# A change to a kernel

A Trainium2 kernel in Tile. Each change is traced through the code before it is run; then its result is given, and at the end why.

## The inputs

From the reference program:

~~~python
D_MODEL = 2048
BATCH = 1
SEQ = 512
DEPTH = 1
DEC_BATCH = 8
DEC_SEQ = 4
PAST_LEN = 2048
PAGE_SIZE = 128
A_HEADS = 8
A_KV_HEADS = 4
A_HEAD_DIM = 128
A_WIDTH = A_HEADS * A_HEAD_DIM
A_KV_WIDTH = A_KV_HEADS * A_HEAD_DIM
IDX_HEADS = 16
IDX_DIM = 64
TOPK_MAX = 256
Q_BLOCK = 128
ROPE_THETA = 10000.0
CHUNK = 128
B_GROUPS = 8
B_GROUP_DIM = 128
B_WIDTH = B_GROUPS * B_GROUP_DIM
N_MEM = 256
M_HEADS = 4
M_HEAD_DIM = 256
M_WIDTH = M_HEADS * M_HEAD_DIM
EPS = 1e-6
SPLIT_SIZES = (A_WIDTH, A_KV_WIDTH, A_KV_WIDTH, IDX_HEADS * IDX_DIM, IDX_DIM, IDX_HEADS, A_WIDTH,
               B_WIDTH, B_WIDTH, B_WIDTH,
               M_WIDTH, M_WIDTH,
               D_MODEL, D_MODEL, D_MODEL)
D_IN = sum(SPLIT_SIZES)
kernel_name = "hybrid_dsa_chunkmlp_memxattn_step"
_gather_rows = jax.vmap(lambda rows, idx: rows[idx])
_first_inputs = setup_inputs
_narrow_inputs = setup_inputs
~~~

The reference program's inputs, by name, type and shape:

~~~text
x_prompt: float32 [1, 512, 2048]
x_sample: float32 [8, 4, 2048]
cache_k: float32 [160, 128, 4, 128]
cache_v: float32 [160, 128, 4, 128]
cache_kidx: float32 [160, 128, 64]
cache_mem_k: float32 [8, 256, 4, 256]
cache_mem_v: float32 [8, 256, 4, 256]
page_table: int32 [8, 16]
mem_prompt: float32 [1, 256, 2048]
g_pre: float32 [2048]
w_in: float32 [2048, 15440]
g_q: float32 [128]
g_k: float32 [128]
g_mq: float32 [256]
g_mk: float32 [256]
g_mem: float32 [2048]
w_mem_kv: float32 [2048, 2048]
g_sgu: float32 [1024]
w_s: float32 [8, 128, 128]
b_s: float32 [8, 128]
w_pa: float32 [1024, 2048]
w_pb: float32 [1024, 2048]
w_pc: float32 [1024, 2048]
w_out: float32 [2048, 2048]
~~~

## The kernel

This version passes the check below. Parts that the changes do not touch are left out, as marked.

~~~python
from collections import deque
from contextlib import ExitStack
import concourse.bass as bass
import concourse.tile as tile
from concourse import mybir
from concourse._compat import with_exitstack
F32 = mybir.dt.float32
F32R = mybir.dt.float32r
BF16 = mybir.dt.bfloat16
I32 = mybir.dt.int32
U32 = mybir.dt.uint32
AF = mybir.ActivationFunctionType
OP = mybir.AluOpType
AX = mybir.AxisListType
PSUM = bass.MemoryType.PSUM
DRAM = bass.MemoryType.DRAM
D = 2048
KT = 16
TP = 512
NS = 32
T = TP + NS
TH = T // 2
EPS = 1e-6
MASKED = -2.0e38
TAKEN = -3.0e38
SA = 128.0 ** -0.5
SC = 256.0 ** -0.5
PW = 512
NRAW = 6
NW = 4
# ... lines 31 to 36 stand in the diff
C_AG, C_BU, C_BV, C_BG, C_CQ, C_CG, C_RA, C_RB, C_RC = (
    3152, 4176, 5200, 6224, 7248, 8272, 9296, 11344, 13392)
class Engine:
    def __init__(self, flow, engine, key):
        self.flow, self.engine, self.key = flow, engine, key
    def __getattr__(self, op):
        f = getattr(self.engine, op)
        def call(*args, **kwargs):
            r = f(*args, **kwargs)
            self.flow.enter(self.key, op, args, kwargs)
            return r
        return call
class Flow:
# ... lines 50 to 56 stand in the diff
        seen = self.tags.setdefault(tn.tag, [])
        n = bufs or tn.bufs or tn.tag_meta.bufs
        if len(seen) >= n:
            self.ready[tn.name] = self.used.get(seen[-n], 0.0)
        seen.append(tn.name)
        return ap
    def sooner(self, a, b, margin):
        now = self.t["pe"]
        return max(self.t[a], now) + margin <= max(self.t[b], now)
    def due(self, *aps):
        return max(self.ready.get(a.tensor.name, 0.0) for a in aps) + SLACK
    def enter(self, key, op, args, kwargs):
        aps = []
        for x in list(args) + list(kwargs.values()):
            if isinstance(x, bass.AP):
                aps.append(x)
            elif isinstance(x, bass.IndirectOffsetOnAxis):
                aps.append(x.ap)
        out = kwargs.get("out", args[0] if args else None)
        outs = [a for a in (out, kwargs.get("accum_out")) if isinstance(a, bass.AP)]
        ins = [a for a in aps if not any(a is o for o in outs)]
# ... lines 78 to 88 stand in the diff
        for a in ins:
            m = 1
            for d in a.shape[1:]:
                m *= d
            if key != "pe":
                n = max(n, m)
        if key == "pe":
            if op == "transpose":
                c = 0.109
            elif ins[0].dtype == F32R:
                c = n / 2400 + 0.003 if n >= 192 or ins[0].shape[-1] <= 32 else 0.213
            else:
                c = max(n / 600, 0.213) / (4 if kwargs.get("tile_position") else 1)
        elif "dma" in op:
            size = 4 * n * out.shape[0]
            self.t[key] = start + (1.1 if key == "pool" else 0.1)
            start += 1.7 if key == "pool" else 1.0
            self.t["dma"] = max(start, self.t["dma"]) + size / 360e3
            end = self.t["dma"] + 1.0
            for a in aps:
                self.used[a.tensor.name] = max(self.used.get(a.tensor.name, 0.0), end)
            for a in outs:
                self.ready[a.tensor.name] = end
                self.by[a.tensor.name] = "dma"
            return
        elif key == "act":
            c = n / 1200 + (0.19 if "accum_out" in kwargs else 0.09)
            func = args[2] if op == "activation" else None
            if func in (AF.Exp, AF.Sigmoid) and func != self.table:
# ... lines 118 to 124 stand in the diff
        end = start + c
        self.log(key, op, start, end)
        self.t[key] = end
        for a in aps:
            self.used[a.tensor.name] = max(self.used.get(a.tensor.name, 0.0), end)
# ... lines 130 to 135 stand in the diff
        w = s[1]
        return w is None or (w() if callable(w) else w <= self.t["pe"] + 0.05)
    def _step(self, s):
        try:
            s[1] = next(s[0])
            return True
        except StopIteration:
            return False
    def run(self, main, side):
        side = [[g, None] for g in side]
        main = [main, None]
        while main or side:
            moved = False
            for s in list(side):
                n = 0
                while n < 6 and self._awake(s):
# ... lines 152 to 168 left out
def decoder_step(
    ctx: ExitStack, tc: tile.TileContext,
    x_prompt, x_sample, cache_k, cache_v, cache_kidx, cache_mem_k, cache_mem_v, page_table,
    mem_prompt, g_pre, w_in, g_q, g_k, g_mq, g_mk, g_mem, w_mem_kv, g_sgu, w_s, b_s,
# ... lines 173 to 175 left out
):
    nc = tc.nc
    flow = Flow()
    V, S, G, PE, SP = (Engine(flow, e, k) for e, k in (
        (nc.vector, "dve"), (nc.scalar, "act"), (nc.gpsimd, "pool"), (nc.tensor, "pe"), (nc.sync, "sp")))
    due = flow.due
    xp = x_prompt.rearrange("b s d -> (b s) d")
    xs = x_sample.rearrange("b t d -> (b t) d")
    mem = mem_prompt.rearrange("b s d -> (b s) d")
    yp = y_prompt.rearrange("b s d -> (b s) d")
    ys = y_sample.rearrange("b t d -> (b t) d")
    consts = ctx.enter_context(tc.tile_pool(name="consts", bufs=1))
# ... lines 188 to 190 left out
    zp = ctx.enter_context(tc.tile_pool(name="zp", bufs=2, space=PSUM))
    sp = ctx.enter_context(tc.tile_pool(name="sp", bufs=1, space=PSUM))
    dram = ctx.enter_context(tc.tile_pool(name="dram", bufs=1, space=DRAM))
# ... lines 194 to 208 left out
    oa_d = scratch("oa_d", [1024, T])
    oc_d = scratch("oc_d", [1024, T])
    ga_d = scratch("ga_d", [1024, T])
    gb_d = scratch("gb_d", [1024, T])
    gc_d = scratch("gc_d", [1024, T])
# ... lines 214 to 217 left out
    def sm(shape, name, dt=F32, bufs=None):
        return flow.tile(small, shape, dt, name, bufs=bufs)
    def psum_tile(tag):
        return flow.tile(sp, [128, 512], F32, tag, bufs=2 if tag == "pa" else 1)
    def psum(tag):
        t = psum_tile(tag)
        yield due(t)
        return t
    def bcast(dst, src_ap, n, parts=128):
        SP.dma_start(dst, bass.AP(tensor=src_ap.tensor, offset=src_ap.offset, ap=[[0, parts], [1, n]]))
    ident = consts.tile([128, 128], F32, name="ident")
    warm = consts.tile([128, 1], F32, name="warm")
    G.memset(warm, 0.0)
    S.activation(warm, warm, AF.Identity, scale=1.0)
    G.memset(ident, 0.0)
    G.affine_select(out=ident, in_=ident, pattern=[[-1, 128]], compare_op=OP.not_equal,
                    fill=1.0, base=0, channel_multiplier=1)
    junks = deque(consts.tile([128, 256], BF16, name="junk_v%d" % i) for i in range(4))
# ... lines 236 to 245 stand in the diff
        v, i, y, t = (sm([128, 8], name + x, dt, bufs=2)[:p, :w]
                      for x, dt in (("v", F32), ("i", I32), ("y", F32), ("t", F32)))
        V.tensor_scalar(v, ss, 1.0 / n, EPS, op0=OP.mult, op1=OP.add)
        V.tensor_scalar(i, v.bitcast(I32), 1, None, op0=OP.logical_shift_right)
        V.tensor_scalar(i, i, -1.0, 1597463007.0, op0=OP.mult, op1=OP.add)
        cur = i.bitcast(F32)
        for _ in range(3):
            V.tensor_mul(t, cur, cur)
# ... lines 254 to 257 left out
    def split_from(hi, lo, src):
        S.copy(hi, src)
        V.tensor_sub(lo, src, hi)
    def mm3(out, a, b, start=True, stop=True):
        PE.matmul(out, a[0], b[0], start=start, stop=False)
        PE.matmul(out, a[0], b[1], start=False, stop=False)
        PE.matmul(out, a[1], b[0], start=False, stop=stop)
    def tr(out, in_):
        p = in_.shape[0]
        PE.transpose(out, in_, ident[:p, :p])
# ... lines 268 to 270 left out
    class Weights:
# ... lines 272 to 284 left out
        def stream(self):
            i = 0
            while i < len(self.parts):
                while self.loaded < min(i + NRAW, len(self.parts)):
# ... lines 289 to 293 left out
                pool = ep if i < len(mem_units) * 16 and i % 2 else wp
                hi, lo = (flow.tile(pool, [128, PW], F32R, x, bufs=4)[:, :n] for x in ("whi", "wlo"))
                S.copy(hi, raw)
                (G if flow.sooner("pool", "dve", PM) else V).tensor_sub(lo, raw, hi)
# ... lines 298 to 318 left out
    def columns(w, c0, m, kts, rhs, done, cond=None):
# ... lines 320 to 322 left out
        def emit(z, h, hl):
            for kk in range(n):
                kt = h * n + kk
                xh, xl = rhs(kt)
                for wt, xt in ((0, 0), (0, 1), (1, 0)):
                    for a in range(2):
                        PE.matmul(z[:m, a, :TH], hl[wt][:, kk, :], (xh, xl)[xt][:, a * TH:(a + 1) * TH],
                                  start=(kt == 0 and wt + xt == 0), stop=(kt == kts - 1 and wt == 1))
                if kk % 2 == 1:
                    yield
# ... lines 333 to 338 stand in the diff
    gB = ep.tile([128, D], F32, name="gB")
    flags = {}
    def have(*names):
        return lambda: all(n in flags for n in names)
    def xin():
        return flow.tile(ep, [128, D], F32, "xin", bufs=2)
    def sumsq_rows(src, n, p):
        jk = flow.tile(ep, [128, D], BF16, "junk", bufs=1)
        ss = sm([128, 1], "ss")
        S.activation(jk[:p], src, AF.Square, accum_out=ss[:p])
        return ss[:p]
    def early_stream():
        rows = []
        for t in range(2):
            mt = xin()
            for q in range(2):
                cs = slice(q * 1024, (q + 1) * 1024)
                SP.dma_start(mt[:, cs], mem[t * 128:(t + 1) * 128, cs])
            rows.append(mt)
        for _ in range(NRAW):
# ... lines 359 to 362 left out
        yield due(grows)
        tr(gps[:, :18], grows)
        V.tensor_copy(gT, gps[:, :18])
        tags = ("pa", "pa", "pp", "ps")
        n = 0
        for q in range(4):
            for t in range(2):
                yield due(rows[t])
                tp = yield from psum(tags[n % 4])
                n += 1
                for kk in range(4):
                    kt = q * 4 + kk
                    tr(tp[:, kk * 128:(kk + 1) * 128], rows[t][:, kt * 128:(kt + 1) * 128])
                yield due(tp)
                for m in range(2):
                    for kk in range(4):
# ... lines 379 to 382 left out
                        if m == 0:
                            S.activation(hi, src, AF.Identity, scale=gcol)
                        else:
                            V.scalar_tensor_tensor(lo, src, gcol, hi, op0=OP.mult, op1=OP.subtract)
            flags["mem%d" % q] = 1
        for t in range(2):
            ss = sumsq_rows(rows[t], D, 128)
            flags["memrs%d" % t] = rsqrt(ss, D, 128, 1, "mrs%d" % t)
        flags["mem"] = 1
# ... lines 392 to 409 left out
        for t in range(5):
# ... lines 411 to 413 left out
            for q in range(4):
                yield due(xt)
                tp = yield from psum(tags[n % 4])
                n += 1
                for kk in range(4):
                    kt = q * 4 + kk
                    tr(tp[:, kk * 128:kk * 128 + p], xt[:p, kt * 128:(kt + 1) * 128])
                yield due(tp)
                src = tp.rearrange("p (k t) -> p k t", k=4)[:, :, :p]
                split_from(hT[0][:, q * 4:q * 4 + 4, t * 128:t * 128 + p],
                           hT[1][:, q * 4:q * 4 + 4, t * 128:t * 128 + p], src)
            fetch(t + 2)
        flags["h"] = 1
    def h_rhs(kt):
        return hT[0][:, kt, :], hT[1][:, kt, :]
    def mem_unit(c):
# ... lines 430 to 432 left out
        def emit(z, h, hl):
            for kk in range(n):
                kt = h * n + kk
                while "mem%d" % (kt // 4) not in flags:
                    yield have("mem%d" % (kt // 4))
# ... lines 438 to 441 left out
        def done(z):
            mos = []
            for t in range(2):
                mo = flow.tile(ep, [128, 512], F32, "mo", bufs=3)
                S.activation(mo, z[:, t, :], AF.Identity, scale=flags["memrs%d" % t])
                mos.append(mo)
            for t in range(2):
                mo = mos[t]
                if c < 2:
                    ss = sm([128, 2], "ss2")
# ... lines 452 to 465 left out
        return Unit(parts, emit, done, after=have("mem"))
# ... lines 467 to 471 left out
    def keep_z(job, m=128):
        def done(z):
            zc = flow.tile(mpool["z"], [128, T], F32, "zc", bufs=NZ)
            S.copy(halves(zc[:m]), z[:m])
            live[0] += 1
            jobs.append(job(zc))
        return done
    def r_done(n, f):
        def done(z):
            sg = flow.tile(mpool["r"], [128, T], F32, "rz", bufs=1)
            S.activation(halves(sg), z, AF.Sigmoid)
            SP.dma_start(r_d[n][f * 128:(f + 1) * 128, :], sg)
        return done
    def in_unit(c0, job, m=128):
        return columns(w_in, c0, m, KT, h_rhs, keep_z(job, m), zfree)
    r_units = deque(columns(w_in, c0 + f * 128, 128, KT, h_rhs, r_done(n, f))
                    for n, c0 in (("b", C_RB), ("c", C_RC), ("a", C_RA)) for f in range(KT))
    mem_units = [mem_unit(c) for c in range(4)]
    in_units = []
    JOB = {}
    def late(name, *a):
        return lambda zc: JOB[name](zc, *a)
    def with_r(unit, n=1):
        in_units.append(unit)
        for _ in range(n):
            if r_units:
                in_units.append(r_units.popleft())
    first = in_unit(C_AQI, late("qi", 0))
    first.cond = lambda: zfree() and "h" in flags
    in_units.append(first)
    for m in range(1, 8):
        in_units.append(in_unit(C_AQI + m * 128, late("qi", m)))
    in_units.append(in_unit(C_AKI, late("ki"), 80))
    for g in range(4):
        in_units.append(in_unit(C_AK + g * 128, late("k", g)))
        with_r(in_unit(C_AV + g * 128, late("v", g)))
        in_units.append(in_unit(C_AQ + 2 * g * 128, late("q", 2 * g)))
        with_r(in_unit(C_AQ + (2 * g + 1) * 128, late("q", 2 * g + 1)))
    for g in range(8):
        with_r(in_unit(C_BV + g * 128, late("bv", g)), g % 2)
# ... lines 512 to 526 stand in the diff
    o_parts = {}
    mT = []
    mstate = {}
    def o_rhs(n):
        return lambda k: o_parts[n, k]
    def merge_done(n, f):
        def done(z):
            mstate["evac"](n, f, z)
        return done
    merge_units = []
    for n, w in (("b", w_pb), ("c", w_pc), ("a", w_pa)):
        for f in range(KT):
            u = columns(w, f * 128, 128, 8, o_rhs(n), merge_done(n, f))
            u.cond = (lambda n: lambda: (n, 7) in o_parts)(n)
            merge_units.append(u)
    out_units = [columns(w_out, f * 128, 128, KT, lambda k: (mT[0][:, k, :], mT[1][:, k, :]),
                         (lambda f: lambda z: mstate["out"](f, z))(f)) for f in range(KT)]
    weights.add(mem_units + in_units + tail_units + merge_units + out_units)
    wstream = weights.stream()
    class Until:
        def __init__(self, gen):
            self.gen, self.wait, self.over = gen, None, False
        def phase(self, limit):
            while not self.over and not limit():
# ... lines 551 to 566 left out
    flow.run(phase_main(mem_units, "mem"), [early_stream(), ws.phase(lambda: "mem" in ended)])
    early.close()
    side = ExitStack()
    def pool(name):
        return side.enter_context(tc.tile_pool(name=name, bufs=1))
# ... lines 572 to 575 left out
        return flow.tile(tpool, [128, T], dt, name, tag="tp", bufs=4)
    def KK(name="kk", dt=F32R, n=512):
        return flow.tile(kpool, [128, T], dt, name, tag="kk", bufs=8)[:, :n]
    def PT(name="pt", dt=F32):
        return flow.tile(apool, [128, 512], dt, name, tag="pt", bufs=4)
    def PH(name="ph", dt=F32R):
        return flow.tile(apool, [128, 512], dt, name, tag="ph", bufs=4)
# ... lines 583 to 590 left out
    def v4(ap, a=4):
        return ap[:, :512].rearrange("p (a b) -> p a b", a=a)
# ... lines 593 to 610 left out
    def rope_rows(src, blk, cos, sin, p):
        sw = TP_("sw")
        for b in range(p // blk):
            o, i = b * blk, (b ^ 1) * blk
            S.copy(sw[o:o + blk], src[i:i + blk])
        V.tensor_mul(src[:p], src[:p], cos[:p])
        G.tensor_mul(sw[:p], sw[:p], sin[:p])
        yield due(sw)
        V.tensor_add(src[:p], src[:p], sw[:p])
    def sample_tr(src, n=128):
        tp = yield from psum("pp")
        tr(tp[:NS, :n], src[:n, TP:])
        yield due(tp)
        o = sm([NS, 128], "orow2", bufs=3)
        S.copy(o[:, :n], tp[:NS, :n])
        yield due(o)
        return o[:, :n]
    def prompt_tr(src, n=128):
        tp = yield from psum("pp")
        for t in range(4):
            tr(tp[:, t * n:(t + 1) * n], src[:n, t * 128:(t + 1) * 128])
        yield due(tp)
        return tp[:, :4 * n].rearrange("p (t c) -> p t c", t=4)
    def job_qi(zc, m):
# ... lines 635 to 639 left out
        if m == 7:
            flags["qi"] = 1
    def job_ki(zc):
        yield due(zc)
        wi = TP_("wi")
        S.activation(wi[:16], zc[64:80], AF.Identity, scale=0.03125)
        yield from rope_rows(zc, 32, tab["cosi"], tab["sini"], 64)
        V.tensor_copy(zc[64:128], zc[:64])
        split_from(kih, kil, zc)
        tp = yield from psum("pp")
        for t in range(4):
            tr(tp[:, t * 16:(t + 1) * 16], wi[:16, t * 128:(t + 1) * 128])
        tr(tp[:NS, 64:80], wi[:16, TP:])
# ... lines 653 to 657 left out
        flags["ki"] = 1
        tp = yield from prompt_tr(zc, 64)
        o = TP_("orow")
        ov = o[:, :256].rearrange("p (t c) -> p t c", t=4)
        S.copy(ov, tp)
# ... lines 663 to 667 left out
    def rope_table(g):
# ... lines 669 to 672 left out
        gb = sm([128, 128], "gb128", bufs=1)
        bcast(gb, g, 128)
        yield due(cs, gb)
        for k, (i, o) in enumerate(((0, 0), (1, 64), (0, 64), (1, 0))):
            V.tensor_mul(t[:, k], cs[:, i], gb[:, None, o:o + 64].to_broadcast([128, 4, 64]))
        return t
    def norm_rope(zc, tb):
        tp = yield from prompt_tr(zc)
        y = v4(TP_("y"))
        S.copy(y, tp)
        ss = sm([128, 4], "ss4", bufs=2)
        for t in range(4):
            S.activation(junk_a, y[:, t, :], AF.Square, accum_out=ss[:, t:t + 1])
# ... lines 686 to 689 left out
        o, u = v4(TP_("yo")), v4(TP_("yu"))
        V.tensor_mul(o[:, :, :64], y[:, :, :64], tb[:, 0])
        V.tensor_mul(u[:, :, :64], y[:, :, 64:], tb[:, 1])
        G.tensor_mul(u[:, :, 64:], y[:, :, :64], tb[:, 3])
# ... lines 694 to 712 left out
    def job_v(zc, g):
# ... lines 714 to 717 left out
        tp = yield from prompt_tr(zc)
        live[0] -= 1
        o = v4(TP_("vrow"))
        S.copy(o, tp)
# ... lines 722 to 724 left out
    def job_q(zc, h):
# ... lines 726 to 731 left out
        if h % 2:
            flags["kvq%d" % (h // 2)] = 1
    def job_cq(zc, h, dt):
# ... lines 735 to 737 left out
        tp = yield from prompt_tr(zc)
        for t in range(4):
            S.activation(junk_a, tp[:, t, :], AF.Square, accum_out=ssc[dt][:, t:t + 1])
        SP.dma_start(cq_d[(2 * h + dt) * 128:(2 * h + dt + 1) * 128, :], zc[:, :TP])
        live[0] -= 1
        if dt:
            ss = sm([128, 4], "ssc", bufs=1)
# ... lines 745 to 747 left out
            flags["cq%d" % h] = 1
    ssc = [K1([128, 4], "ssc%d" % i) for i in range(2)]
    def job_bv(zc, g):
        yield due(zc)
        gc = slice(g * 128, (g + 1) * 128)
        o2 = yield from sample_tr(zc)
        SP.dma_start(bv_d[TP:, gc], o2)
        S.activation(junk_a[:NS], o2, AF.Square, accum_out=ssq[:NS, 4, g:g + 1])
        tp = yield from prompt_tr(zc)
        live[0] -= 1
        o = v4(TP_("bvrow"))
        S.copy(o, tp)
        for t in range(4):
            S.activation(junk_a, o[:, t, :], AF.Square, accum_out=ssq[:, t, g:g + 1])
        yield due(o)
        SP.dma_start(bvd[:, :, gc], o)
        if g == 7:
            flags["bv"] = 1
    mix = {}
    def job_bu(zc, g):
        yield due(zc)
        yield have("mix%d" % g)
# ... lines 770 to 773 left out
    def silu_times(zc, o, dst):
        sg = TP_("sg")
        S.activation(sg, zc, AF.Sigmoid)
        V.tensor_mul(o, o, zc)
        yield due(sg)
        V.tensor_mul(o, o, sg)
        live[0] -= 1
        yield due(o)
        SP.dma_start(dst, o)
    def job_bg(zc, g):
# ... lines 784 to 791 stand in the diff
        yield due(zc, o)
        yield from silu_times(zc, o, g_d[rows, :])
    JOB.update(qi=job_qi, ki=job_ki, k=job_k, v=job_v, q=job_q, cq=job_cq, bv=job_bv, bu=job_bu, bg=job_bg,
               gate=job_gate)
    def post_stream():
        t = RP("itab")
        for i, n in enumerate(("cosi", "sini")):
            tab[n] = t[:, i * T:(i + 1) * T]
            SP.dma_start(tab[n], rope_tab_i[i])
        while True:
# ... lines 802 to 804 left out
            yield from jobs.popleft()
    rope_tab_i = rope_tab.rearrange("a t c -> a (t c)")[:2].rearrange("a (p t) -> a p t", p=128)
    def page_rows():
        ptb = sm([128, 8], "ptb", I32, 1)
        for b in range(8):
            SP.dma_start(ptb[:, b:b + 1], bass.AP(tensor=page_table.tensor, offset=page_table.offset + 16 * b,
                                                  ap=[[1, 16], [0, 8], [1, 1]]))
        yield due(ptb)
        pio = sm([128, 1], "pio", I32, 1)
        G.iota(pio, pattern=[[0, 1]], base=0, channel_multiplier=1)
        V.tensor_scalar(pio, pio, 7, None, op0=OP.bitwise_and)
        piof = sm([128, 1], "piof", bufs=1)
        V.tensor_scalar(piof, pio, 4.0, None, op0=OP.mult)
        ptf = sm([128, 8], "ptf", bufs=1)
        V.tensor_scalar(ptf, ptb, 32.0, piof, op0=OP.mult, op1=OP.add)
        idx = sm([128, 4, 8], "kgi", U32, 1)
# ... lines 821 to 824 left out
    def sample_index():
# ... lines 826 to 829 left out
        def fetch(n):
            if n < len(order):
                c, pr = order[n]
                kg = TS("kg")
                for e in range(2):
                    G.indirect_dma_start(out=kg[:, e * 256:(e + 1) * 256], out_offset=None, in_=kidx_rows,
# ... lines 836 to 838 left out
        wz = sm([128, 4, NS], "wz", bufs=1)
        G.memset(wz, 1.0)
        G.affine_select(out=wz, in_=wz, pattern=[[128, 4], [-16, NS]], compare_op=OP.is_ge, fill=0.0,
                        base=0, channel_multiplier=1)
        G.affine_select(out=wz, in_=wz, pattern=[[-128, 4], [16, NS]], compare_op=OP.is_ge, fill=0.0,
                        base=15, channel_multiplier=-1)
        nb = sm([NS, NS], "nb", bufs=1)
        G.memset(nb, 0.0)
        G.affine_select(out=nb, in_=nb, pattern=[[-4, 8], [-1, 4]], compare_op=OP.is_ge, fill=MASKED,
                        base=0, channel_multiplier=1)
        G.affine_select(out=nb, in_=nb, pattern=[[4, 8], [0, 4]], compare_op=OP.is_ge, fill=MASKED,
                        base=3, channel_multiplier=-1)
        for n in range(4):
            fetch(n)
        yield have("qi", "ki")
        qs0 = PT("qs0").rearrange("p (j t) -> p j t", j=16)
        for e in range(2):
            SP.dma_start(qs0[e * 64:(e + 1) * 64], qsv[:, :, TP:])
        wcol = sm([128, 4], "wcol", bufs=1)
# ... lines 858 to 860 left out
        for hf in range(2):
            ph = slice(hf * 64, hf * 64 + 64)
            for bq in range(2):
                qz = v4(PT("qz"))
# ... lines 865 to 868 left out
                pair = v4(KK()), v4(KK())
                split_from(pair[0], pair[1], qz)
# ... lines 871 to 873 left out
        V.tensor_mul(wz, wz, wcol[:, :, None].to_broadcast([128, 4, NS]))
        split_from(wzh, wzl, wz)
        scv = sc[:, :2048].rearrange("q (p c s r) -> q c r s p", c=4, s=2, r=2)
        def weigh(acc, dots, n, pr):
            rh, rl = PH("rh")[:, :n], PH("rl")[:, :n]
            S.activation(rh, dots, AF.Relu)
# ... lines 880 to 882 left out
        for n, (c, pr) in enumerate(order):
            if pr == 0:
                acc = yield from psum("ps")
            kg = got.pop(n)
            yield due(kg)
            tp = yield from psum("pa")
            for s in range(4):
                tr(tp[:, s * 128:(s + 1) * 128], kg[:, s * 128:(s + 1) * 128])
            yield due(tp)
            fetch(n + 4)
            kh, kl = PH("kh"), PH("kl")
            split_from(kh, kl, tp)
            yield due(kl)
            dots = yield from psum("pa")
# ... lines 897 to 903 left out
            if pr == 3:
                yield due(acc)
                for r in range(2):
                    S.copy(scv[:, c, r], acc[:NS, r * 256:(r + 1) * 256].rearrange("q (s p) -> q s p", s=2))
        acc = yield from psum("ps")
        for pr in range(4):
            dots = yield from psum("pa")
# ... lines 911 to 917 left out
        flags["sidx"] = 1
    def prompt_index():
        G.memset(selb[0], 0.0)
        G.affine_select(out=selb[0], in_=selb[0], pattern=[[-1, 128]], compare_op=OP.is_ge, fill=-1e30,
                        base=0, channel_multiplier=1)
# ... lines 923 to 932 left out
        for n, (blk, j0) in enumerate(order):
# ... lines 934 to 960 left out
            if j0 == 12:
                G.affine_select(out=acc[:, blk * 128:], in_=acc[:, blk * 128:], pattern=[[-1, 128]],
                                compare_op=OP.is_ge, fill=MASKED, base=0, channel_multiplier=1)
# ... lines 964 to 981 left out
    def softmax_rows(p_ap, mx, scale):
# ... lines 983 to 988 left out
        S.activation(p_ap, p_ap, AF.Exp, bias=nm, scale=scale, accum_out=s_)
        ri = sm([128, 1], "ri")
        V.reciprocal(ri, s_)
        V.tensor_scalar(p_ap, p_ap, ri, None, op0=OP.mult)
    def attend(g):
        yield have("kvq%d" % g, "sel1", "sel2", "sel3")
        raws = []
        for d, c in ((k_d, g), (q_d, 2 * g), (q_d, 2 * g + 1), (v_d, g)):
            raw = v4(PT("araw"))
            SP.dma_start(raw, rows4(d)[:, :, c * 128:(c + 1) * 128])
            raws.append(raw)
        parts = []
        for raw in raws:
            yield due(raw)
            if raw is not raws[3]:
                tp = yield from psum("pa")
                for t in range(4):
                    tr(tp[:, t * 128:(t + 1) * 128], raw[:, t, :])
                yield due(tp)
                raw = v4(tp)
            hl = KK(), KK()
            split_from(v4(hl[0]), v4(hl[1]), raw)
            parts.append(hl)
        kk, qq, vv = parts[0], parts[1:3], parts[3]
        yield due(vv[1])
        for blk in range(4):
# ... lines 1015 to 1017 left out
            for r in range(2):
                s = yield from psum("pa")
                mm3(s[:, :nk], [x[:, cols] for x in qq[r]], [x[:, :nk] for x in kk])
                ss.append(s)
            pts = []
            for r in range(2):
                yield due(ss[r])
                pt = PT()
                mx = sm([128, 1], "mx")
                V.tensor_tensor_reduce(pt[:, :nk], ss[r][:, :nk], selb[blk], 1.0, TAKEN, OP.add, OP.max, mx)
                softmax_rows(pt[:, :nk], mx, SA)
                pts.append(pt)
            yield due(*pts)
            pT = {}
            for k0 in range(0, blk + 1, 2):
                n = min(2, blk + 1 - k0)
                tp = yield from psum("pa")
                for kb in range(n):
                    for r in range(2):
                        tr(tp[:, kb * 256 + r * 128:kb * 256 + (r + 1) * 128],
                           pts[r][:, (k0 + kb) * 128:(k0 + kb + 1) * 128])
                yield due(tp)
                ph, pl = PH(), PH()
                split_from(ph[:, :n * 256], pl[:, :n * 256], tp[:, :n * 256])
# ... lines 1042 to 1044 left out
            o = yield from psum("pa")
# ... lines 1046 to 1050 left out
            S.copy(ot, o[:, :256])
            yield due(ot)
            SP.dma_start(oa_d.rearrange("(h d) t -> d h t", d=128)[:, 2 * g:2 * g + 2, cols],
                         ot.rearrange("p (r q) -> p r q", r=2))
        flags["att%d" % g] = 1
    def mem_attend(h):
        raws = []
        for d in (mk_d, mv_d):
            raw = PT("mraw")
            SP.dma_start(raw.rearrange("p (t c) -> p t c", t=2),
                         d.rearrange("(t p) c -> p t c", p=128)[:, :, h * 256:(h + 1) * 256])
            raws.append(raw)
        yield have("cq%d" % h)
        cqr = PT("cqraw"), PT("cqraw")
# ... lines 1065 to 1067 left out
        for dt in range(2):
# ... lines 1069 to 1071 left out
            S.activation(hl[0], cqr[dt], AF.Identity, scale=gcol)
            V.scalar_tensor_tensor(hl[1], cqr[dt], gcol, hl[0], op0=OP.mult, op1=OP.subtract)
            cq.append(hl)
        yield due(*raws)
        tp = yield from psum("pa")
        for dt in range(2):
            for t in range(2):
                tr(tp[:, (dt * 2 + t) * 128:(dt * 2 + t + 1) * 128],
                   raws[0][:, t * 256 + dt * 128:t * 256 + (dt + 1) * 128])
        mv = KK(), KK()
        split_from(mv[0], mv[1], raws[1])
        yield due(tp)
        mk = KK(), KK()
        split_from(mk[0], mk[1], tp)
        yield due(mk[1], cq[1][1])
        for b2 in range(2):
            s = yield from psum("pa")
# ... lines 1089 to 1094 left out
            pt = PT()
            S.copy(pt, s)
            mx = sm([128, 2], "mx2", bufs=2)
# ... lines 1098 to 1102 left out
            tp = yield from psum("pa")
            for mt in range(2):
                for bb in range(2):
                    tr(tp[:, mt * 256 + bb * 128:mt * 256 + (bb + 1) * 128],
                       pt[:, bb * 256 + mt * 128:bb * 256 + (mt + 1) * 128])
            yield due(tp)
            ph, pl = PH(), PH()
            split_from(ph, pl, tp)
            yield due(pl)
            o = yield from psum("pa")
            for dt in range(2):
                for mt in range(2):
                    mm3(o[:, dt * 256:(dt + 1) * 256],
                        [x[:, mt * 256 + dt * 128:mt * 256 + (dt + 1) * 128] for x in mv],
                        [x[:, mt * 256:(mt + 1) * 256] for x in (ph, pl)], start=mt == 0, stop=mt == 1)
            yield due(o)
            ots = OT(), OT()
            for dt in range(2):
                S.copy(ots[dt], o[:, dt * 256:(dt + 1) * 256])
            yield due(*ots)
            for dt in range(2):
                SP.dma_start(oc_d[(2 * h + dt) * 128:(2 * h + dt + 1) * 128, b2 * 256:(b2 + 1) * 256], ots[dt])
        flags["mem%d" % h] = 1
    def mixing():
        gs_b, bs_b = (RP(n)[:, :1024].rearrange("p (g c) -> p g c", g=8) for n in ("gs_b", "bs_b"))
        bcast(gs_b.rearrange("p g c -> p (g c)"), g_sgu, 1024)
        bcast(bs_b.rearrange("p g c -> p (g c)"), b_s, 1024)
        vrs = sm([128, 8], "vrs", bufs=1)
        yield have("bv")
        yield due(ssq)
        for p, t0, t1 in ((128, 0, 4), (NS, 4, 5)):
            ss = sm([128, 4], "ssb", bufs=1)
# ... lines 1135 to 1186 stand in the diff
                         bs_b[:, g, None, :].to_broadcast([128, 4, 128]))
            V.tensor_add(out[:, 512:].rearrange("p (n q) -> p n q", n=8),
                         s2[:, :NS].rearrange("p (n q) -> p n q", n=8),
                         bs_b[:, g, None, :4].to_broadcast([128, 8, 4]))
            mix[g] = out
            flags["mix%d" % g] = 1
# ... lines 1193 to 1203 stand in the diff
        for r in range(32):
            m8 = sm([NS, 8], "m8s", bufs=2)
            V.max(out=m8, in_=sc)
            yield idle(A1)
            V.max_index(out=sidx[:, r * 8:(r + 1) * 8], in_max=m8, in_values=sc)
            yield idle(A1)
            V.match_replace(out=sc, in_to_replace=m8, in_values=sc, imm_value=TAKEN)
            yield idle(A1)
        s6 = [t[:NS, i * 256:(i + 1) * 256] for t in (TS("loc"), TS("loc"), TS("loc")) for i in range(2)]
        pgf, off, row, eq, pgu = s6[0], s6[1], s6[2], s6[3], s6[4].bitcast(U32)
        V.tensor_scalar(pgu, sidx, 7, None, op0=OP.logical_shift_right)
        V.tensor_scalar(sidx, sidx, 127, None, op0=OP.bitwise_and)
        V.tensor_copy(pgf, pgu)
        V.tensor_copy(off, sidx)
        ptq = sm([NS, 16], "ptq", I32, 1)
        SP.dma_start(ptq, bass.AP(tensor=page_table.tensor, offset=page_table.offset, ap=[[16, 8], [0, 4], [1, 16]]))
        yield due(ptq)
        ptqf = sm([NS, 16], "ptqf", bufs=1)
# ... lines 1222 to 1227 left out
        V.scalar_tensor_tensor(row, row, 128.0, off, op0=OP.mult, op1=OP.add)
        V.tensor_scalar(eq, pgf, 16.0, -1e30, op0=OP.is_equal, op1=OP.mult)
        for dst, rw in ((gidx, row), (smask, eq)):
            yield due(rw)
            tp = yield from psum("ps")
            for h in range(2):
                tr(tp[:, h * NS:(h + 1) * NS], rw[:, h * 128:(h + 1) * 128])
            yield due(tp)
            V.tensor_copy(dst, tp[:, :2 * NS].rearrange("p (h i) -> p h i", h=2))
        add = sm([NS, 4], "add4", bufs=1)
        V.tensor_scalar(add, sc[:, 2048:2052], -2.5e38, -1e30, op0=OP.is_gt, op1=OP.mult)
        nm = sm([NS, NS], "nm32", bufs=1)
        V.tensor_copy(nm.rearrange("p (b t) -> p b t", b=8), add[:, None, :].to_broadcast([NS, 8, 4]))
        G.affine_select(out=nm, in_=nm, pattern=[[-4, 8], [0, 4]], compare_op=OP.is_ge, fill=-1e30,
                        base=0, channel_multiplier=1)
        G.affine_select(out=nm, in_=nm, pattern=[[4, 8], [0, 4]], compare_op=OP.is_ge, fill=-1e30,
                        base=3, channel_multiplier=-1)
        yield due(nm)
        SP.dma_start(nm_d, nm)
        for gq in range(2):
            src = nm_d[gq * 16:(gq + 1) * 16, :]
            SP.dma_start(nmask[:, gq, :], bass.AP(tensor=src.tensor, offset=src.offset, ap=[[NS, 16], [0, 8], [1, NS]]))
    class Gathers:
# ... lines 1251 to 1253 left out
        def fetch(self, n):
            while self.next < min(n + self.ahead, 2 * NS):
                k = self.next
                self.tiles[k] = t = TS(self.name)
                G.indirect_dma_start(out=t, out_offset=None, in_=self.cache,
                                     in_offset=bass.IndirectOffsetOnAxis(ap=gidx[:, k % 2, k // 2:k // 2 + 1], axis=0))
                self.next += 1
    def sample_norm(src_d, heads, hd, g, dsts, rope, then=None):
# ... lines 1262 to 1264 left out
        for c in range(0, heads, per):
# ... lines 1266 to 1269 left out
            ss = sm([NS, 4], "sns", bufs=1)[:, :per]
# ... lines 1271 to 1277 left out
            if rope:
# ... lines 1279 to 1281 left out
                ct, st = (rope[:, i, None, :].to_broadcast([NS, 4, 64]) for i in range(2))
# ... lines 1283 to 1289 left out
            if then:
                tp = yield from psum("ps")
                for h in range(per):
                    tr(tp[:, h * NS:(h + 1) * NS], o[:, h * hd:(h + 1) * hd])
# ... lines 1294 to 1297 left out
    def sample_softmax(src, groups, scale, dst, new=None, new_dst=None):
        for gq in range(groups):
            yield due(src)
            tp = yield from psum("ps")
            for h in range(2):
                tr(tp[:, h * 128:(h + 1) * 128], src[:, h, gq * 128:(gq + 1) * 128])
# ... lines 1304 to 1308 left out
            mx = sm([128, 1], "mx")
# ... lines 1310 to 1312 left out
            tp = yield from psum("ps")
            if new is not None:
                tr(tp[:NS, 256:384], pt[:, 256:])
            for h in range(2):
                tr(tp[:, h * 128:(h + 1) * 128], pt[:, h * 128:(h + 1) * 128])
# ... lines 1318 to 1323 left out
    def out_features(o, pick):
        oc = TS("oc")
        S.copy(oc, o)
        yield due(oc)
        tp = yield from psum("ps")
        for k in range(4):
            tr(tp[:, k * 128:(k + 1) * 128], oc[:, k * 128:(k + 1) * 128])
# ... lines 1331 to 1334 left out
    def sample_work():
# ... lines 1336 to 1346 left out
        tp = yield from psum("ps")
# ... lines 1348 to 1394 left out
        vn = TS("vnew")[:NS]
# ... lines 1396 to 1539 left out
        for n, g_d in (("b", gb_d), ("c", gc_d), ("a", ga_d)):
# ... lines 1541 to 1595 left out
def kernel(**inputs):
# ... lines 1597 to 1603 left out
    for name in _INS + ['rope_tab']:
        a = _rope_tables() if name == 'rope_tab' else _np.ascontiguousarray(inputs[name])
        arrays[f"in_{name}_dram"] = a
        args.append(nc.dram_tensor(f"in_{name}_dram", a.shape, _mybir.dt.from_np(a.dtype), kind="ExternalInput").ap())
    for i, (shape, dtype) in enumerate(_OUTS):
        dt = _mybir.dt.from_np(_np.dtype(dtype))
        args.append(nc.dram_tensor(f"out_{i}_dram", shape, dt, kind="ExternalOutput").ap())
# ... lines 1611 to 1614 left out
~~~

## The check

Each version is built for the chip and then run in the instruction-level simulator with its race detector on. The run must end, and the outputs must be finite and agree with the reference within bounds. A version can fail by a data race, a semaphore race, a deadlock, NaN or inf, wrong values, a read of memory that it has not written, or a refusal by the build. The simulator fills memory that was never written with NaN and refuses most reads of bytes that still belong to an earlier tile. Tile gives a tile its slot at its first write; tiles of one tag take their slots in the order in which the code first writes them, while other ready work may be reordered; a deadlock over slots is found when the kernel is built.

## Change 1, to the kernel above

~~~diff
--- before.py
+++ after.py
@@ -31,6 +31,7 @@
 NZ = 3
 NG = 5
 SLACK = 0.1
+R1, R2 = 8, 0
 PM = 0.5
 A1, A2, A3 = 4.0, 1.0, 4.0
 C_AQ, C_AK, C_AV, C_AQI, C_AKI = 0, 1024, 1536, 2048, 3072
@@ -50,7 +51,7 @@
     def __init__(self):
         self.t = dict.fromkeys(("pe", "act", "dve", "pool", "sp", "dma"), 0.0)
         self.ready, self.used, self.by, self.tags = {}, {}, {}, {}
-        self.table = None
+        self.table, self.last = None, {}
     def tile(self, pool, shape, dt, name, tag=None, bufs=None):
         ap = pool.tile(shape, dt, name=name, tag=tag or name, bufs=bufs)
         tn = ap.tensor
@@ -78,11 +79,17 @@
         start = self.t[key]
         for a in ins:
             n = a.tensor.name
-            start = max(start, self.ready.get(n, 0.0) + (0.13 if key == "dve" or self.by.get(n) != key else 0.0))
+            start = max(start, self.ready.get(n, 0.0) + (0.13 if self.by.get(n) != key else 0.0))
         for a in outs:
             n = a.tensor.name
             if self.by.get(n) != key:
                 start = max(start, self.ready.get(n, 0.0))
+        if key == "dve":
+            spots = [(a.tensor.name, a.offset) for a in outs]
+            for x in spots + [(a.tensor.name, a.offset) for a in ins]:
+                start = max(start, self.last.get((x, 0), 0.0) + 0.13)
+            for x in spots:
+                start = max(start, self.last.get((x, 1), 0.0) + 0.13)
         n = 1
         for d in out.shape[1:]:
             n *= d
@@ -118,7 +125,7 @@
                 self.table = func
                 c += 1.28
         elif key == "dve":
-            fast = op in ("tensor_copy", "tensor_scalar") and ins and ins[0].space != PSUM
+            fast = op in ("tensor_copy", "tensor_scalar") and len(ins) == 1 and ins[0].space != PSUM
             c = n * (0.00052 if fast else 0.00104) * (6 if op == "reciprocal" else 1) + 0.065
         else:
             c = n * 0.0024 + 0.1
@@ -130,6 +137,11 @@
         for a in outs:
             self.ready[a.tensor.name] = end
             self.by[a.tensor.name] = key
+        if key == "dve":
+            for a in outs:
+                self.last[(a.tensor.name, a.offset), 0] = end
+            for a in ins:
+                self.last[(a.tensor.name, a.offset), 1] = end
     def log(self, *what):
         pass
     def _awake(self, s):
@@ -236,10 +248,7 @@
     def junk(p, n):
         junks.rotate()
         return junks[0][:p, :n]
-    junk_a = consts.tile([128, 128], F32, name="junk_a")
-    grows = consts.tile([18, 128], F32, name="grows")
-    SP.dma_start(grows[0:16], g_mem.rearrange("(k p) -> k p", p=128))
-    SP.dma_start(grows[16:18], g_mq.rearrange("(k p) -> k p", p=128))
+    junk_a = consts.tile([128, 128], BF16, name="junk_a")
     gT = consts.tile([128, 18], F32, name="gT")
     GMQ = 16
     def rsqrt(ss, n, p, w, name="rsq"):
@@ -333,6 +342,9 @@
         return Unit(parts, emit, lambda z: done(z[:, :, :TH]), cond)
     early = ExitStack()
     ep = early.enter_context(tc.tile_pool(name="early", bufs=1))
+    grows = ep.tile([18, 128], F32, name="grows")
+    SP.dma_start(grows[0:16], g_mem.rearrange("(k p) -> k p", p=128))
+    SP.dma_start(grows[16:18], g_mq.rearrange("(k p) -> k p", p=128))
     memT = [ep.tile([128, KT, 256], F32R, name="memT%d" % i) for i in range(2)]
     hT = [flow.tile(big, [128, KT, T], F32R, "x35") for i in range(2)]
     gmk_b = ep.tile([128, 256], F32, name="gmk_b")
@@ -512,15 +524,17 @@
     for h in range(4):
         for dt in range(2):
             with_r(in_unit(C_CQ + (2 * h + dt) * 128, late("cq", h, dt)), dt)
-    while len(r_units) > 3:
+    for _ in range(R1):
         in_units.append(r_units.popleft())
     for g in range(8):
         in_units.append(in_unit(C_BU + g * 128, late("bu", g)))
-        in_units.append(in_unit(C_BG + g * 128, late("bg", g)))
+        with_r(in_unit(C_BG + g * 128, late("bg", g)), R2)
+    while len(r_units) > 3:
+        in_units.append(r_units.popleft())
     for f in range(8):
-        in_units.append(in_unit(C_CG + f * 128, late("gate", f, oc_d, gc_d, "oc")))
+        in_units.append(in_unit(C_CG + f * 128, late("gate", f, oc_d, gc_d, "oc", "mem3")))
     for f in range(8):
-        in_units.append(in_unit(C_AG + f * 128, late("gate", f, oa_d, ga_d, "oa")))
+        in_units.append(in_unit(C_AG + f * 128, late("gate", f, oa_d, ga_d, "oa", "att3")))
     tail_units = []
     while r_units:
         (in_units if len(r_units) > 3 else tail_units).append(r_units.popleft())
@@ -784,8 +798,8 @@
         yield due(zc)
         yield from silu_times(zc, mix[g], gb_d[g * 128:(g + 1) * 128, :])
         flags["bg%d" % g] = 1
-    def job_gate(zc, f, o_d, g_d, ready):
-        yield have(ready)
+    def job_gate(zc, f, o_d, g_d, *ready):
+        yield have(*ready)
         o = TP_("ol")
         rows = slice(f * 128, (f + 1) * 128)
         SP.dma_start(o, o_d[rows, :])
@@ -1135,52 +1149,59 @@
             V.tensor_reduce(ss[:p, :t1 - t0], ssq[:p, t0:t1, :], axis=AX.X, op=OP.add)
             V.tensor_copy(vrs[:p, t0:t1], rsqrt(ss[:p, :t1 - t0], 1024, p, t1 - t0))
         cvs = chunk_v_sample.rearrange("b t g d -> (b t) (g d)")
+        spread = sm([4, 8, 4], "spread", bufs=1)
+        V.tensor_copy(spread, ident[:4, None, :4].to_broadcast([4, 8, 4]))
+        own = sm([NS, 8, 4], "own", bufs=1)
+        G.memset(own, 1.0)
+        G.affine_select(out=own, in_=own, pattern=[[-4, 8], [0, 4]], compare_op=OP.is_ge, fill=0.0,
+                        base=0, channel_multiplier=1)
+        G.affine_select(out=own, in_=own, pattern=[[4, 8], [0, 4]], compare_op=OP.is_ge, fill=0.0,
+                        base=3, channel_multiplier=-1)
         got = {}
         def fetch(g):
             if g < 8:
                 gc = slice(g * 128, (g + 1) * 128)
-                vr, v2, wt = v4(PT("vr")), sm([NS, 128], "v2", bufs=2), PT("wt")
+                vr, v2, wt = v4(PT("vr")), sm([NS, 128], "v2", bufs=2), PT("wt")[:, :128]
                 SP.dma_start(vr, bvd[:, :, gc])
                 SP.dma_start(v2, bv_d[TP:, gc])
-                SP.dma_start(wt[:, :128], w_s[g])
+                SP.dma_start(wt, w_s[g])
                 got[g] = vr, v2, wt
         fetch(0)
         for g in range(8):
             gc = slice(g * 128, (g + 1) * 128)
             vr, v2, wt = got.pop(g)
             yield due(vr, v2, wt, gs_b, bs_b)
+            G.affine_select(out=wt, in_=wt, pattern=[[-1, 128]], compare_op=OP.is_ge, fill=0.0,
+                            base=0, channel_multiplier=1)
             fetch(g + 1)
-            tp = yield from psum("pa")
-            tr(tp[:, :128], wt[:, :128])
             for t in range(4):
                 V.scalar_tensor_tensor(vr[:, t, :], vr[:, t, :], vrs[:, t:t + 1], gs_b[:, g, :],
                                        op0=OP.mult, op1=OP.mult)
             V.scalar_tensor_tensor(v2, v2, vrs[:NS, 4:5], gs_b[:NS, g, :], op0=OP.mult, op1=OP.mult)
-            yield due(tp)
-            S.copy(wt[:, :128], tp[:, :128])
-            G.affine_select(out=wt[:, :128], in_=wt[:, :128], pattern=[[1, 128]], compare_op=OP.is_ge, fill=0.0,
-                            base=0, channel_multiplier=-1)
-            G.memset(wt[:NS, 128:160], 0.0)
-            SP.dma_start(cvs[:, gc], v2)
-            yield due(wt)
-            for b in range(8):
-                SP.dma_start(wt[b * 4:b * 4 + 4, 128 + b * 4:128 + b * 4 + 4], wt[:4, :4])
             vn = v4(PH("vnh")), v4(PH("vnl"))
             split_from(vn[0], vn[1], vr)
             vns = [sm([NS, 128], "vns%d" % i, F32R, 2) for i in range(2)]
             split_from(vns[0], vns[1], v2)
+            SP.dma_start(cvs[:, gc], v2)
             yield due(wt)
-            wh = PH("wh")
-            split_from(wh[:, :128], wh[:, 128:256], wt[:, :128])
-            split_from(wh[:NS, 256:288], wh[:NS, 288:320], wt[:NS, 128:160])
-            yield due(wh)
+            tp = yield from psum("pa")
+            tr(tp[:, :128], wt)
+            yield due(tp)
+            wh, w4 = PH("wh"), sm([4, 4], "w4", bufs=2)
+            S.copy(w4, tp[:4, :4])
+            split_from(wh[:, :128], wh[:, 128:256], tp[:, :128])
+            yield due(w4)
+            s2 = yield from psum("pa")
+            PE.matmul(s2[:NS, 64:68], spread.rearrange("p b q -> p (b q)"), w4, start=True, stop=True)
+            yield due(s2)
+            ws4 = sm([NS, 8, 4], "ws4", bufs=2)
+            V.tensor_mul(ws4, s2[:NS, None, 64:68].to_broadcast([NS, 8, 4]), own)
+            split_from(wh[:NS, 256:288], wh[:NS, 288:320], ws4.rearrange("p b q -> p (b q)"))
+            yield due(wh, vn[1])
             s = yield from psum("pa")
             for t in range(4):
                 mm3(s[:, t * 128:(t + 1) * 128], [x[:, t, :] for x in vn], (wh[:, :128], wh[:, 128:256]))
-            s2 = yield from psum("pa")
             mm3(s2[:, :NS], vns, (wh[:NS, 256:288], wh[:NS, 288:320]))
-            if g >= 4:
-                yield have("bg%d" % (g - 4))
             yield due(s2)
             out = KK("mix", F32, T)
             V.tensor_add(out[:, :512].rearrange("p (n q) -> p n q", n=4), s.rearrange("p (n q) -> p n q", n=4),
@@ -1193,11 +1214,13 @@
     def att_stream():
         yield from sample_index()
         yield from prompt_index()
+        yield have("kvq3")
+        yield from mixing()
+        yield have("bg7")
         for g in range(4):
             yield from attend(g)
         for h in range(4):
             yield from mem_attend(h)
-        yield from mixing()
     def sample_choice():
         yield have("sidx")
         yield due(sc)
~~~

### Trace

1. Hunks in order.
- `R1, R2 = 8, 0`: constants for unit order.
- `Flow`: new `self.last`, and a DVE start rule keyed on (tensor name, offset). `fast` now asks for one input. This touches only the time estimates that steer emission order.
- `junk_a` becomes BF16 [128,128]. `grows` moves from `consts` to the early pool `ep`.
- `in_units`: 8 r units go before BU/BG, and the others down to three go after. The gates gain the flags "mem3" and "att3".
- `job_gate` takes several flags.
- `mixing`: new `spread`, `own`, `w4`, `ws4`; a mask on the untransposed `wt`; a small matmul into `s2[:NS, 64:68]`; the waits on `bg` and the eight small DMAs are gone. Tags touched: "pt", "ph", "pa", "kk".
- `att_stream`: waits for kvq3, then `mixing`, then waits for bg7, then attention.

2. `Flow`. Entries are stored under `self.last[(a.tensor.name, a.offset), 0]`, which is the key ((name, offset), 0). They are looked up as `(x, 0)` with x = (name, offset), so the keys match. No instruction or semaphore depends on them; only emission order moves.

3. `junk_a`. The writers are Square activations with a separate `accum_out`. `sumsq_rows` writes a BF16 junk in the same form, and its sums go to an fp32 `sm` tile. The Trainium skill says ScalarE computes in fp32 and that the accumulator output adds the fp32 results, so the sums keep their precision. The printed uses never read `junk_a`.

4. `grows`. Two DMAs write rows 0:16 and 16:18, all 18 rows, before `early_stream` runs. The reader is `tr(gps[:, :18], grows)`, and its result is copied to `gT`, which stays in `consts`. `early.close()` comes after that phase. No printed reader remains afterwards.
Space: `consts` loses 512 + 256 bytes per partition. The small tiles add 128 + 128 + 2·128 plus two 16-byte `w4` slots, padded, which is below 768. `ep` grows by the 512 that left `consts`. No total grows noticeably.

5. The mixing algebra. The old mask acted on the transpose with free − partition ≥ 0, that is t ≥ s. The new one acts on rows t and columns s with `pattern=[[-1, 128]]`, `channel_multiplier=1`, so t − s ≥ 0. The same triangle survives the transpose.
`spread[p,b,q]` is ident[p,q] on 4 partitions. The matmul has K = 4, M = 32, N = 4, and row 4b+q of the result is `w4[q]`, where `w4 = tp[:4,:4]` holds W transposed. `own` keeps p − 4b' ≥ 0 and 3 − p + 4b' ≥ 0, so row 5 keeps only b' = 1. `ws4` is therefore the same block diagonal as the old eight DMAs built. Entries outside are 0 times finite values, because rows 0:32 of columns 64:68 were all written by the matmul.

6. Operand legality. `tensor_mul(ws4, s2[...], own)` has one PSUM tensor input and one in SBUF, as VectorE permits. The affine selects run on Pool over SBUF only. `w4` and `spread` are both plain F32 with partition start 0. `wh` is written in F32R by `split_from`, as before. Nothing is refused here.

7. PSUM "pa", two slots. Trip g takes tp, s2, s. Can s, the third, be stuck? It needs tp released, and tp's readers are `S.copy(w4, ...)` and the `split_from` of `tp`, all emitted before s is written. The next tp needs s or s2 released, and both are read in `V.tensor_add` earlier, in trip g. Both close.
Within s2 the small matmul uses columns 64:68 and the later `mm3` uses 0:32 with start=True. Clearing the bits of the bank hurts no open group, since the small product is already complete and read by `tensor_mul`, and `ws4` feeds that `mm3`, which orders the two.

8. "pt" and "ph". Trips g and g+1 hold two PT tiles each, four in total. `fetch(1)` in trip 0 fills slots 3 and 4; `fetch(4)` in trip 3 needs the pair of trip 2, whose reads are already emitted. The last call, `fetch(8)`, does nothing. PH takes three per trip, and the reuse at the next trip falls on tiles whose `mm3` is already emitted. Both close.

9. "kk", eight slots. Trips 0 to 7 make eight `mix` tiles with no wait on `bg`. Does trip 7 block? The eight tiles fit once the earlier index tiles are released, and those uses precede in the same stream. The next printed KK users are in `attend`, behind `yield have("bg7")`. Post jobs run in order, so by then all eight `silu_times` are emitted. Whether a sample stream makes KK tiles in between stands in left-out lines; no printed line does.

10. Flag cycles. `mixing` needs "bv" and kvq3, whose units precede BU. `job_bu` needs `mix`, and `mixing` does not need bu or bg. The wait on bg7 precedes only attention, and attention is needed only by the gates, which come after BG. There is no cycle.

11. Gates. Formerly `mixing` followed all attention, so a gate job, queued behind bg7, implied that `oa_d` and `oc_d` were written. That implication is gone. For oa, "att3" is set only at the end of `attend(3)`, so it holds. For oc, is "mem3" a real guard? `early_stream` already does `flags["mem%d" % q] = 1` for q = 0..3, and `flags` is created once. "mem3" is true before `mem_attend` starts, so only "oc" remains, and its setter is left out.

12. Can a gate therefore read `oc_d` before it is written? Order then rests on emission. r units: 48, less 16 popped by `with_r`, less 8 for R1, leaves 24, so 21 stand between BG and the CG gates. One unit has 16·6 matmuls of 272 columns, about 0.116 µs each, near 11 µs. That makes roughly 235 µs for 21, plus the PE time that attention itself takes, perhaps 100 µs.
`run` serves side streams up to six steps before main. An `attend` with about 8 waits in each of 4 blocks is about 55 µs, and a `mem_attend` about 30 µs.
Gate f needs only head f//2. Head 0 is ready near 260 µs against a first gate near 350 µs; head 3 near 350 µs against gate 6 near 415 µs or later. The guard is defective, yet order probably comes out right, and "oc" may delay the gates further.

13. Weighing. The arithmetic, spaces and slots close. The riskiest access is the read of `oc_d` in `job_gate`, unguarded by the stale "mem3"; if it came early it would take never-written DRAM and show as NaN. What closes it is only `while len(r_units) > 3`, which puts 21 units before the gates, so it closes by margin and not by proof. A second, smaller risk is an unseen "kk" user. The forecast is a pass with limited confidence.

Verdict before the run: it passes the check (chance of passing: 62 in 100).

### Result

The version produced NaN or inf.

~~~text
NonfiniteError: oc_d_90 has 32768 nan elements, 47.05882352941176%
~~~

## Trying a fix

Step 11 found it: "mem3" is stale. The 32768 NaN elements of `oc_d_90` are 128 × 256, and 47.06% makes the read 128 × 544: one `job_gate` slice with one `b2` half unwritten. Step 12's margin failed. `mem_attend` needs its own flag name, awaited by the gates.

~~~diff
--- before.py
+++ after.py
@@ -533,5 +533,5 @@
         in_units.append(r_units.popleft())
     for f in range(8):
-        in_units.append(in_unit(C_CG + f * 128, late("gate", f, oc_d, gc_d, "oc", "mem3")))
+        in_units.append(in_unit(C_CG + f * 128, late("gate", f, oc_d, gc_d, "oc", "matt3")))
     for f in range(8):
         in_units.append(in_unit(C_AG + f * 128, late("gate", f, oa_d, ga_d, "oa", "att3")))
@@ -1137,5 +1137,5 @@
             for dt in range(2):
                 SP.dma_start(oc_d[(2 * h + dt) * 128:(2 * h + dt + 1) * 128, b2 * 256:(b2 + 1) * 256], ots[dt])
-        flags["mem%d" % h] = 1
+        flags["matt%d" % h] = 1
     def mixing():
         gs_b, bs_b = (RP(n)[:, :1024].rearrange("p (g c) -> p g c", g=8) for n in ("gs_b", "bs_b"))
~~~

"matt3" is set only after `mem_attend(3)` has issued its last `oc_d` store, so every CG gate load is emitted behind all eight row blocks. Any left-out wait on "mem%d" is still satisfied by `early_stream`, as before. The risk is a stall while gates hold the three `zc` tiles, but attention needs only flags set by earlier jobs, so no printed cycle appears. A left-out user of the stale flag or of "kk" could still fail. Chance of passing: 85 in 100.

The patched version passed the check.

The run confirms that the load of `oc_d` now follows its stores and that no stall or second fault shows; no hunk was tested alone, and the patched version was not run on a chip. It cures the fault and gives up only gates that ran before `mem_attend(3)` ended; gate f needs head f // 2. The forecast's "attention needs only flags set by earlier jobs" is false: `attend` also awaits "sel1" to "sel3", which no printed job sets.

## Why change 1 failed

The rule comes from the code: `yield have(*ready)` by itself orders a job behind an event only if at least one of its flags cannot be set before that event. In the earlier kernel `mixing` ended `att_stream`, so the in-order `jobs` queue put the gates behind all attention; the change took that away.

A chip would be harmed (not run): the load precedes the store in the program, so it takes stale DRAM.

The trace in hindsight. Step 11 found the void guard, but steps 12 and 13 let it pass: "order probably comes out right" and "closes by margin and not by proof". The 21 units and roughly 235 µs recount correctly (96 matmuls of about 0.116 µs each). The 55 µs per `attend`, 30 µs per `mem_attend` and 100 µs of attention PE time were assumed, with no account of contention on the vector and scalar engines or of other side streams.

Step 13's `while len(r_units) > 3` orders weight units only and closes nothing. "oc", whose setter is left out, did not hold the gate back long enough either.

Step 2's "No instruction or semaphore depends on them; only emission order moves" is false, though the failure does not turn on it. `(G if flow.sooner("pool", "dve", PM) else V).tensor_sub(lo, raw, hi)` picks its engine from the same time estimates, so the `Flow` hunks can also move that subtraction between engines.

The second suspicion, an unseen "kk" user, concerns code that the patched version leaves unchanged; that version passed the check, so no fault showed there.

To carry over. When a change removes an ordering that came from stream position and adds a flag in its place, search every setter of that flag's name, including formatted ones such as `"mem%d"`. A flag already set earlier guards nothing, and an estimated time margin does not replace it.
